# A change to a kernel

A Trainium2 kernel in raw Bass. Each change is traced through the code before it is run; then its result is given, and at the end why.

## The inputs

From the reference program:

~~~python
D_MODEL = 1024
BATCH = 1
SEQ = 256
DEPTH = 2
CTX_LEN = 256
GRID_W = 64
HEAD_DIM = 64
MIX_W = D_MODEL
A_HEADS = D_MODEL // (4 * HEAD_DIM)
A_DK = HEAD_DIM // 2
A_DV = HEAD_DIM
A_W = A_HEADS * HEAD_DIM
B_HEADS = 3 * D_MODEL // (8 * HEAD_DIM)
B_KV_HEADS = 2
B_W = B_HEADS * HEAD_DIM
B_KV_W = B_KV_HEADS * HEAD_DIM
C_HEADS = 3 * D_MODEL // (8 * HEAD_DIM)
C_W = C_HEADS * HEAD_DIM
WIN_H = 8
WIN_W = 16
Q_BLOCK = 128
ROPE_THETA = 10000.0
EPS = 1e-6
SPLIT_SIZES = (A_W, A_W, A_W, A_W, B_W, B_KV_W, B_KV_W, B_W, C_W, C_W, C_W, C_W)
IN_W = sum(SPLIT_SIZES)
N_MIXERS = 2
RMS_EPS = 1e-6
LN_EPS = 1e-5
GMLP_EXPAND = 2
GMLP_WIDTH = GMLP_EXPAND * D_MODEL
GMLP_CHUNK = 128
GMLP_GROUPS = 8
GMLP_GROUP_WIDTH = GMLP_WIDTH // GMLP_GROUPS
HEADS_PER_GROUP = D_MODEL // HEAD_DIM
DILATED_GROUPS = ((128, 1), (512, 4), (2048, 16))
N_DIL_GROUPS = len(DILATED_GROUPS)
ATTN_WIDTH = HEADS_PER_GROUP * HEAD_DIM
ATTN_BLOCK = 128
N_A_LAYERS = (DEPTH + 1) // 2
def setup_inputs(seed=0):
    out = dict(first_inputs(seed))
    for name, value in second_inputs(seed + 1).items():
        if name != "x":
            out[name + "_2"] = value
    return out
def setup_inputs(seed=0):
    import zlib
    import numpy as np
    out = dict(_drawn_inputs(seed))
    spreads = {}
    factors = {'norm_g': 4.282,
     'b_ada': 4.317,
     'diff_q_norm': 8.0,
     'diff_k_norm': 8.0,
     'lambda_q1': 5.256,
     'lambda_k1': 7.892,
     'lambda_q2': 8.0,
     'lambda_k2': 8.0,
     'diff_subln': 6.096,
     'gqa_q_norm': 8.0,
     'gqa_k_norm': 8.0,
     'nat_q_norm': 8.0,
     'nat_k_norm': 8.0,
     'nat_rpb': 8.0,
     'a_ln_b_2': 30.265,
     'norm_post_2': 4.885,
     'a_ln_g_2': 8.0,
     'a_b_s_2': 4.253}
    for name, (base, spread) in spreads.items():
        noise = np.random.default_rng([zlib.crc32(name.encode()), seed]).standard_normal(out[name].shape)
        drawn = base * np.exp(spread * noise) if base else spread * noise
        out[name] = jnp.asarray(drawn.astype(out[name].dtype))
    for name, factor in factors.items():
        out[name] = (out[name] * factor).astype(out[name].dtype)
    return out
~~~

## The kernel

This version passes the check below. Parts that the changes do not touch are left out, as marked.

~~~python
import math
from contextlib import ExitStack
import numpy as np
import concourse.bass as bass
from concourse import mybir
F32 = mybir.dt.float32
F32R = mybir.dt.float32r
ALU = mybir.AluOpType
ACT = mybir.ActivationFunctionType
AX = mybir.AxisListType.X
P = 128
D = 1024
SEQ = 256
KT = D // P
NC = 512
HD = 64
A_HEADS, B_HEADS, B_KV, C_HEADS = 4, 6, 2, 6
EPS = 1e-6
LN_EPS = 1e-5
NEG = -1e30
GRID_W, WIN_H, WIN_W = 64, 8, 16
# ... lines 22 to 33 left out
X_TILES, CTX_TILES = (0, 1), (2, 3)
# ... lines 35 to 40 left out
DIN_COLS = [2 * i for i in range(9)] + [18, 19] + [2 * i + 1 for i in range(9)]
GIN_COLS = [4, 5, 6, 7, 0, 1, 2, 3, 8, 9, 10, 11]
# ... lines 43 to 52 left out
    tt = FIRST_TURNED.get((c, n, k))
# ... lines 54 to 57 left out
    return ALL_TILES if ph in ("in0", "out0", "in1") else X_TILES
# ... lines 59 to 64 left out
RAW = 3
# ... lines 66 to 76 left out
PIECES = (first_pieces() + ada_pieces(1, (4, 5)) + pieces_of("out0") + pieces_of("in1")
# ... lines 78 to 131 left out
    if ph in FIRST_SCORES:
# ... lines 133 to 144 left out
    for i, tt in enumerate(tts):
# ... lines 146 to 161 left out
    def at(self, key):
        assert key not in self.found, (self.name, key)
        self.value += self.step
        self.found[key] = self.value
        return self.sem, self.step
    def seen(self, key):
        if self.known is None:
            return self.sem, self.step
        return self.sem, self.known[self.name][key]
def first_then_second_block(nc, a, out, known):
    counts = {}
    with ExitStack() as ctx:
# ... lines 174 to 221 left out
        y_out = region(14336, (2, D))
# ... lines 223 to 225 left out
        post_gain = x[:, 2, :]
# ... lines 227 to 244 left out
        SS, RS, NM, Z, RZ, NM1 = 0, 8, 12, 16, 224, 24
        DIFF_SS, DIFF_RS, LN_MV, LN_RS, POST_SS, POST_SUM, POST_RS = 32, 48, 64, 68, 70, 74, 76
# ... lines 247 to 250 left out
        def sm(col, n=1):
            return small[:, col:col + n]
# ... lines 253 to 260 left out
        start_loads = {n: sem(f"loaded_{n}", 16) for n in (
            "rows", "x", "ctx", "tab", "mask", "gains", "lambdas", "rpb", "gate_bias", "bias", "ln", "ws",
            "post", "dil_tab", "dil_mask")}
# ... lines 264 to 272 left out
        squares, rstd, normed = sem("squares"), sem("rstd"), sem("normed")
        tpose, scaled_v, scaled_a = sem("tpose"), sem("scaled_v"), sem("scaled_a")
        h_hi_made, h_lo_made = sem("h_hi_made"), sem("h_lo_made")
        projected = sem("projected")
# ... lines 277 to 279 left out
        values_kept = sem("values_kept")
        tabs_made = sem("tabs_made")
        out_scaled, added = sem("out_scaled"), sem("added")
# ... lines 283 to 288 left out
        post_sum, post_v = sem("post_sum"), sem("post_v")
        dil_rope, dil_heads_made = sem("dil_rope"), sem("dil_heads_made")
        def made_heads(u):
            if u[0] == "din":
                return dil_heads_made.seen(u)
            return (heads_made if roped(*u[1:]) else head_scaled).seen(u)
        def ada_whos(name, j):
            return (0,) if name == "ada1" and j >= 4 else (0, 1)
        def ada_used(p):
            return ada_vector.seen((*p, 1, ada_whos(*p[:2])[-1]))
        bank_for, last_in_bank = {}, {}
        def take(eng, bank, *use):
            if bank in last_in_bank:
                eng.wait_ge(*freed(last_in_bank[bank]))
            last_in_bank[bank] = use
            bank_for[use] = bank
            return banks[bank]
        def bank_of(*use):
            return banks[bank_for[use]]
        def freed(use):
            kind, rest = use[0], use[1:]
            if kind == "proj":
                return freed_by(*rest)
            if kind == "norm":
                _, ph, tt, half = use
                if ph == "in0":
                    return first_scaled(tt, half)
                return (scaled_v if half == 0 else scaled_a).seen((ph, tt))
            if kind == "y":
                return h_lo_made.seen(rest)
            if kind == "heads":
                return heads_turned.seen(rest)
            if kind == "spatial":
                return gated.seen(rest)
            if kind == "ws":
                return setup_a.seen("ws_turned" + str(rest[0]))
            if kind == "rows":
                return setup_v.seen("cols")
            if kind == "ada":
                return ada_kept.seen(rest)
            if kind == "ada_row":
                return ada_row_made.seen(rest[0])
            if kind == "score":
                return exps.seen(rest)
            if kind == "pT":
                return pT_a.seen(rest[0])
            if kind == "out":
                return y_made.seen(rest[0])
            if kind == "dscore":
                return row_max.seen(("dil", rest[0]))
            if kind == "dpT":
                return pT_a.seen(("dil", *rest))
            assert kind == "dout"
            return y_made.seen(("dil", rest[0]))
        def first_scaled(tt, half):
            return (scaled_a if tt % 2 else scaled_v).seen(("in0", tt, half))
        def freed_by(ph, c, tt):
            u = (ph, c, tt)
            if ph in ("out0", "out1"):
# ... lines 348 to 355 stand in the diff
            if pair == PROJ[ph][1] // 2 - 1:
                return projected.seen((ph, c, tiles_of(ph)[-1]))
            return piece_used.seen(p)
        def place_of(ph, kt):
            return (kt + 8) % 16 if ph == "gout" else kt + 8 if ph == "dout" else kt
        def k_tile(ph, c, kt):
            return (kt + 8) % 16 if ph == "gout" and c == 1 else kt
# ... lines 363 to 370 left out
        def head_span(ph, c, tt):
            if ph in ("in0", "in1") and c in CHUNK_HEADS:
                parts = [kept_columns(ph, c, tt, s[0], s[1]) for s in CHUNK_HEADS[c]]
                parts = [q for q in parts if q]
                return parts[0][0], sum(q[1] for q in parts)
            if ph == "din" and DIN_COLS[c] < 18 and (DIN_COLS[c] // 2) % 3 < 2:
                return 0, NC
# ... lines 378 to 394 left out
        def rope_product(eng, to, source, off, pitch, w, d, table):
            h = d // 2
            turned = bass.AP(source, off + h, [[pitch, P], [d, w // d], [-h, 2], [1, h]])
            return eng.tensor_tensor(to.rearrange("p (n a h) -> p n a h", a=2, h=h), turned,
                                     table.rearrange("p (a h) -> p a h", a=2).unsqueeze(1).broadcast_to([P, w // d, 2, h]),
                                     ALU.mult)
# ... lines 401 to 433 left out
        def weight_source(p):
            ph, c, pair = p
            if ph.startswith("ada"):
                src, col = a["w_ada"][int(ph[3])], c * NC
            elif ph in ("in0", "in1"):
                src, col = a["w_in"][int(ph[2])], c * NC
            elif ph in ("out0", "out1"):
                src, col = a["w_out"][int(ph[3])], c * NC
            elif ph == "gin":
                src, col = a["a_w_in_2"][0], GIN_COLS[c] * NC
            elif ph == "gout":
                src, col = a["a_w_out_2"][0], c * NC
                pair = k_tile(ph, c, 2 * pair) // 2
            elif ph == "din":
                src, col = a["b_w_in_2"][0], DIN_COLS[c] * NC
            else:
                src, col = a["b_w_out_2"][0], c * NC
            return src[pair * 2 * P:(pair + 1) * 2 * P, col:col + NC].rearrange("(k p) n -> p k n", p=P)
        @block.sync
        def _(sp):
# ... lines 454 to 465 left out
            for n, p in enumerate(PIECES):
                if n >= RAW:
                    was = PIECES[n - RAW]
                    if was[0].startswith("ada"):
                        sp.wait_ge(*ada_used(was))
                    else:
                        sp.wait_ge(*weights_hi.seen(was))
                        sp.wait_ge(*weights_lo.seen(was))
# ... lines 474 to 477 left out
                if n == 8:
                    sp.wait_ge(*projected.seen(("in0", 0, 3)))
# ... lines 480 to 489 left out
            for tt in X_TILES:
                for c in range(2):
                    sp.wait_ge(*added.seen(("dout", c, tt)))
                    sp.dma_start(o[tt][:, c * NC:(c + 1) * NC], x[:, tt, c * NC:(c + 1) * NC]).then_inc(*stored.at((tt, c)))
            sp.wait_ge(*stored.seen((1, 1)))
        @block.tensor
        def _(pe):
# ... lines 497 to 569 left out
            def product(ph, c, p, k, tt):
# ... lines 571 to 587 left out
                if last:
                    mm.then_inc(*projected.at((ph, c, tt)))
# ... lines 590 to 604 left out
            def project(ph, between=None, after_piece=None, chunk0=0):
# ... lines 606 to 670 left out
            def attention1(layer):
# ... lines 672 to 707 left out
                def attend(i):
                    u = units[i]
                    _, qt, kind, h = u
                    if h == 0 and qt == 0:
                        c = {"A": 1, "B": 3, "C": 6}[kind]
                        for tt in ALL_TILES:
                            pe.wait_ge(*values_kept.seen((ph, c, tt)))
# ... lines 715 to 743 left out
            def attention2():
# ... lines 745 to 777 left out
                def attend(i):
                    qt, h = units[i]
                    if h in (0, DIL_HEADS // 2) and qt == 0:
                        for c in ([8, 5, 2] if h == 0 else [19, 16, 13]):
                            for tt in X_TILES:
                                pe.wait_ge(*values_kept.seen(("din", c, tt)))
                    for part in range(qt + 1):
                        pe.wait_ge(*freed(("dpT", i, part)))
# ... lines 786 to 892 left out
        def _(act):
# ... lines 894 to 903 left out
            def square(ph, tt, half):
                act.activation(junk, x[:, tt, half * NC:(half + 1) * NC], ACT.Square, accum_out=sm(SS + 2 * tt + half)) \
                    .then_inc(*squares.at((ph, tt, half)))
                act.wait_ge(*squares.seen((ph, tt, half)))
            def norm_tile(ph, tt):
# ... lines 909 to 923 left out
                for half in range(2):
                    if half == 1:
                        act.wait_ge(*scaled_a.seen((ph, tt)))
                    act.activation(hT4(h_hi, ph, half * 4, tt), v[:, half * 512:(half + 1) * 512].rearrange("p (k t) -> p k t", k=4),
                                   ACT.Copy).then_inc(*h_hi_made.at((ph, tt, half)))
# ... lines 929 to 944 left out
            def y_part(ph, tt, q):
                act.wait_ge(*tpose.seen((ph, tt, q)))
                act.activation(hT4(h_hi, ph, q * 4, tt), bank_of("y", ph, tt, q)[:, :].rearrange("p (k t) -> p k t", k=4),
                               ACT.Copy).then_inc(*h_hi_made.at((ph, tt, q)))
            def process_in(ph, c, beside, turned):
                for tt in tiles_of(ph):
# ... lines 951 to 955 left out
                    act.wait_ge(*projected.seen(u))
# ... lines 957 to 976 left out
                    last.then_inc(*values_kept.at(u))
# ... lines 978 to 980 left out
            def square_heads(ph, c, k):
# ... lines 982 to 985 left out
                if span:
# ... lines 987 to 989 left out
                    act.wait_ge(*values_kept.seen(u))
                    a_, b_ = span[0], span[0] + span[1]
                    act.activation(sq[:, a_:b_], heads[u[2]][:, a_:b_], ACT.Square).then_inc(*head_sq.at(u))
            def turned_heads(ph, c, tt):
# ... lines 994 to 1017 left out
                act.activation(dst[:, tile0 + t0:tile0 + t0 + n, tt * P:(tt + 1) * P],
                               bank_of("heads", ph, c, tt)[:, t0 * P:(t0 + n) * P].rearrange("p (k t) -> p k t", k=n),
                               ACT.Copy).then_inc(*heads_turned.at((ph, c, tt)))
            def project(ph, process, after_piece=None, turns=None):
                pairs = PROJ[ph][1] // 2
                tts = tiles_of(ph)
                limit = SPLIT_AT[(ph, 0, 0)] + PROJ[ph][0] * pairs if ph == "in0" else len(SPLITS)
                for c in range(PROJ[ph][0] - (1 if FOLLOWING.get(ph) and pairs <= SPLIT else 0)):
                    for n in range(pairs):
                        p = (ph, c, n)
                        if ph in FOLLOWING and c == PROJ[ph][0] - 1 and n >= pairs - SPLIT:
                            continue
                        at = [turned_at(ph, c, n, k) for k in range(2)]
                        if at[0] and at[0][1] in tts:
                            turned_heads(ph, *at[0])
                        if after_piece:
                            after_piece((p, 0))
                        if ph in ("in0", "in1"):
                            square_heads(ph, c - 1, n + 2)
                        if turns:
                            turns(p)
                        if n < pairs - 1:
                            split_until(min(limit, SPLIT_AT[p] + SPLIT + 1))
                        if n < pairs - 1 and at[1] and at[1][1] in tts:
                            turned_heads(ph, *at[1])
                        if n < pairs - 1 or not after_piece:
                            if n == pairs - 1:
                                split_until(min(limit, SPLIT_AT[p] + SPLIT + (1 if ph in FOLLOWING else 0)))
                                process(ph, c)
                                split_until(min(limit, SPLIT_AT[p] + SPLIT + 1))
                        else:
                            process(ph, c, lambda: after_piece((p, 1)),
                                    lambda: turned_heads(ph, *at[1]) if at[1] and at[1][1] in tts else None)
                            split_until(min(limit, SPLIT_AT[p] + SPLIT + 1))
                            continue
                        if after_piece:
                            after_piece((p, 1))
            def attention1(layer):
# ... lines 1056 to 1079 left out
                def keep_turned(i):
# ... lines 1081 to 1085 left out
                    act.activation(pT[i % 2][:, k0:512], bank_of("pT", u)[:, k0:512], ACT.Copy).then_inc(*pT_a.at(u))
# ... lines 1087 to 1126 left out
            def first_h_hi(tt, half):
                act.wait_ge(*first_scaled(tt, half))
                act.activation(hT4(h_hi, "in0", half * 4, tt), first_vt[half][tt % 2].rearrange("p (k t) -> p k t", k=4),
                               ACT.Copy).then_inc(*h_hi_made.at(("in0", tt, half)))
            def first_scale(tt, half):
# ... lines 1132 to 1136 left out
                for i in range(4):
                    kt = 4 * half + i
                    ins = act.activation(first_vt[half][1][:, i * P:(i + 1) * P], bank_of("norm", "in0", tt, half)[:, i * P:(i + 1) * P],
# ... lines 1140 to 1154 left out
            for layer in range(2):
# ... lines 1156 to 1158 left out
                project(ph, lambda ph, c: None)
                for tt in tiles_of(following):
                    act.wait_ge(*added.seen((ph, 0, tt)))
                    square(following, tt, 0)
                def last_squares(tt):
                    if tt in tiles_of(following):
                        act.wait_ge(*added.seen((ph, 1, tt)))
# ... lines 1166 to 1169 left out
            def process_gin(ph, c):
                if c == 1:
                    for half in range(2):
                        act.wait_ge(*tpose.seen(("ws", half)))
                        act.activation(ws_T[:, half * 4:half * 4 + 4, :], bank_of("ws", half)[:, :].rearrange("p (g t) -> p g t", g=4),
                                       ACT.Copy).then_inc(*setup_a.at("ws_turned" + str(half)))
                for tt in X_TILES:
                    u = (ph, c, tt)
                    act.wait_ge(*projected.seen(u))
                    bank = bank_of("proj", *u)
                    if c < 4:
                        act.activation(gv[:, tt, c * NC:(c + 1) * NC], bank[:, :], ACT.Gelu).then_inc(*values_kept.at(u))
                    elif c < 8:
                        act.activation(gu[:, tt, (c - 4) * NC:(c - 3) * NC], bank[:, :], ACT.Gelu).then_inc(*values_kept.at(u))
                    else:
# ... lines 1185 to 1187 left out
                        act.activation(silu_z[j % 4], bank[:, :], ACT.Silu).then_inc(*values_kept.at(u))
            def gated_turns(p):
                if p in GATED_TURNS:
                    for tt in X_TILES:
                        y_part("gout", tt, GATED_TURNS[p])
            project("gin", process_gin, None, gated_turns)
            def post_tile(ph, c, tt):
# ... lines 1195 to 1202 stand in the diff
                act.activation(junk, bank[:, :], ACT.Square, accum_out=sm(POST_SS + 2 * tt + c)) \
                    .then_inc(*values_kept.at(u))
            def process_post(ph, c):
                for tt in X_TILES:
                    post_tile(ph, c, tt)
            def squares_after_post(tt):
                for half in range(2):
                    act.wait_ge(*added.seen(("gout", half, tt)))
                    square("din", tt, half)
            project("gout", process_post, None, gated_turns)
            end_of("gout", lambda tt: post_tile("gout", 1, tt), squares_after_post)
            def process_din(ph, c, beside, turned):
                col = DIN_COLS[c]
                for tt in X_TILES:
# ... lines 1217 to 1221 left out
                    act.wait_ge(*projected.seen(u))
                    src = bank_of("proj", *u)[:, :]
                    if col >= 18:
                        act.activation(dgate[:, tt, (col - 18) * NC:(col - 17) * NC], src, ACT.Silu).then_inc(*values_kept.at(u))
                    else:
                        act.activation(dvals[:, tt, col // 6, (col % 2) * NC:(col % 2 + 1) * NC], src, ACT.Copy) \
                            .then_inc(*values_kept.at(u))
# ... lines 1229 to 1233 left out
            def dil_keep(i):
                qt = dil_unit(i)[0]
                for part in range(qt + 1):
# ... lines 1237 to 1240 left out
                    act.activation(pT2[i % 2][:, lo:lo + n], bank_of("dpT", i, part)[:, 0:n], ACT.Copy).then_inc(*pT_a.at(("dil", i, part)))
            def dil_step(i):
# ... lines 1243 to 1248 left out
                if i in HALF_TURNED:
                    y_part("dout", HALF_TURNED[i], 0)
            project_with("din", process_din, (dil_step, len(steps_beside("din")), 32))
            for tt in X_TILES:
                y_part("dout", tt, 1)
            project("dout", process_post)
            process_post("dout", 1)
        @block.gpsimd
        def _(pool):
# ... lines 1258 to 1261 left out
                               pattern=[[-1, P]], channel_multiplier=1).then_inc(*setup_p.at("ident"))
            pool.memset(sm(POWER), -0.5).then_inc(*setup_p.at("power"))
            half = sm(POWER)
            def power(out_ap, in_ap, n, scale, eps, done, key):
                pool.tensor_scalar(out_ap, in_ap, scale, eps, ALU.mult, ALU.add).then_inc(*means.at((done.name, key)))
                pool.wait_ge(*means.seen((done.name, key)))
# ... lines 1268 to 1277 stand in the diff
            pool.dma_start(win_mask[:, :], a["window"]).then_inc(*start_loads["mask"].at(0))
            for layer in range(2):
                for name, col, n in (("diff_q_norm", 0, 32), ("diff_k_norm", 32, 32), ("gqa_q_norm", 64, 64),
                                     ("gqa_k_norm", 128, 64), ("nat_q_norm", 192, 64), ("nat_k_norm", 256, 64),
                                     ("diff_subln", SUBLN_AT, 64)):
                    pool.dma_start(gains[:, layer, col:col + n], a[name][layer:layer + 1, :].broadcast_to([P, n])) \
# ... lines 1284 to 1288 left out
            def bias_rows(k):
# ... lines 1290 to 1294 left out
                else:
                    pool.wait_ge(*projected.seen(BIAS_ROWS_AFTER[k]))
# ... lines 1297 to 1304 left out
            def load_bias(layer):
                for i in range(2):
                    pool.wait_ge(*bias_out[i].seen(GRID_W // SKEW_ROWS - 2 + i))
                for b in range(2):
                    for h in range(C_HEADS):
                        line = (layer * C_HEADS + h) * RPB_LINES + 1 - b
                        src = a["bias"][line:line + 6, :, WIN_W:WIN_W + GRID_W].rearrange("m q k -> q m k")
                        pool.dma_start(nat_bias[b * GRID_W:(b + 1) * GRID_W, h, :, :], src) \
                            .then_inc(*start_loads["bias"].at((layer, b, h)))
            def mask_bias(layer):
                pool.wait_ge(*start_loads["bias"].seen((layer, 1, C_HEADS - 1)))
                pool.wait_ge(*start_loads["mask"].seen(0))
                for h in range(C_HEADS):
                    ins = pool.tensor_tensor(nat_bias[:, h, :, :], nat_bias[:, h, :, :],
                                             win_mask[:, :].unsqueeze(1).broadcast_to([P, 6, GRID_W]), ALU.add)
                ins.then_inc(*bias_masked.at(layer))
            def make_tabs(layer):
                pool.wait_ge(*start_loads["tab"].seen(0))
                pool.wait_ge(*setup_v.seen("q_gains"))
                for tt in range(2):
                    for q in range(2):
                        for at, d, g in ((0, 32, 0), (32, 64, 64)):
# ... lines 1327 to 1330 left out
                            pool.tensor_tensor(o1.rearrange("p (a h) -> p a h", a=2), g.rearrange("p (a h) -> p a h", a=2),
                                               cos.unsqueeze(1).broadcast_to([P, 2, h]), ALU.mult)
                            pool.tensor_tensor(o2[:, 0:h], minus_sin, g[:, h:d], ALU.mult)
                            ins = pool.tensor_tensor(o2[:, h:d], sin, g[:, 0:h], ALU.mult)
                ins.then_inc(*tabs_made.at(layer))
            def process_in(ph, c, stages):
# ... lines 1337 to 1339 left out
                for k in stages:
                    if k < len(tts):
# ... lines 1342 to 1345 left out
                        power(rs_of(tts[k] % 2, n), ss_of(tts[k] % 2, n), n, 1.0 / d, EPS, head_rstd, u)
# ... lines 1347 to 1365 left out
            def diff_norm(layer):
                for qt in (ALL_TILES if layer == 0 else X_TILES):
                    pool.wait_ge(*y_made.seen((layer, qt, "A", A_HEADS - 1)))
                    pool.wait_ge(*diff_sum.seen((layer, qt, A_HEADS - 1)))
                    power(sm(DIFF_RS + 4 * qt, 4), sm(DIFF_SS + 4 * qt, 4), 4, 1.0 / HD, EPS, diff_rstd, (layer, qt))
                    y = gate[:, qt, 0:256].rearrange("p (h d) -> p h d", d=HD)
                    sub = gains[:, layer, SUBLN_AT:SUBLN_AT + HD].unsqueeze(1).broadcast_to([P, A_HEADS, HD])
                    pool.tensor_tensor(y, y, sub, ALU.mult).then_inc(*diff_normed.at((layer, qt, "gain")))
                    pool.wait_ge(*diff_normed.seen((layer, qt, "gain")))
                    pool.wait_ge(*diff_rstd.seen((layer, qt)))
                    pool.tensor_tensor(y, y, sm(DIFF_RS + 4 * qt, 4).unsqueeze(2).broadcast_to([P, A_HEADS, HD]), ALU.mult) \
# ... lines 1377 to 1394 left out
            pool.dma_start(post_gain, a["norm_post_2"][0:1, :].broadcast_to([P, D])).then_inc(*start_loads["post"].at(0))
# ... lines 1396 to 1401 left out
            for tt in X_TILES:
                pool.wait_ge(*stats.seen(("aggr", tt)))
                power(sm(LN_RS + tt), sm(LN_MV + 2 * tt + 1), 1, 1.0, LN_EPS, rstd, ("ln", tt))
                pool.wait_ge(*ln_v.seen((tt, "gain")))
                pool.tensor_tensor(gv[:, tt, :], gv[:, tt, :], ln_gb[:, 1, :], ALU.add).then_inc(*ln_p.at(tt))
            def post(ph):
# ... lines 1408 to 1418 stand in the diff
            pool.dma_start(post_gain, a["norm_post_2"][1:2, :].broadcast_to([P, D])).then_inc(*start_loads["post"].at(1))
            for c in range(20):
                for tt in X_TILES:
                    u = ("din", c, tt)
                    if head_span(*u):
                        pool.wait_ge(*dil_rope.seen(u))
                        t = heads[turn_slot(*u)]
                        pool.tensor_tensor(t, t, swapped[tt], ALU.add).then_inc(*dil_heads_made.at(u))
            post("dout")
        @block.vector
        def _(dve):
# ... lines 1430 to 1437 left out
            def ada_products(p):
# ... lines 1439 to 1445 left out
                for k in range(2):
                    for who in ada_whos(name, j):
                        to, w, c = ada_sums[:, who, :], raw[:, slot, k, :], cvec[:, 2 * pair + k, who:who + 1]
                        if pair == 0 and k == 0:
                            dve.tensor_scalar(to, w, c, None, ALU.mult).then_inc(*ada_vector.at((*p, k, who)))
                            continue
                        dve.wait_ge(*ada_vector.seen((*p, 0, who) if k else (name, j, pair - 1, 1, who)))
                        dve.scalar_tensor_tensor(to, w, c, to, ALU.mult, ALU.add).then_inc(*ada_vector.at((*p, k, who)))
            def ada_keep(name, j):
                layer = int(name[3])
                if j < 4:
                    b = 56 + 24 * layer + 4 * j
                    dve.wait_ge(*ada_summed.seen((name, j)))
                    dve.tensor_tensor(ada_cols[:, 4 * j:4 * j + 4, :], bank_of("ada", name, j)[:, 0:8].rearrange("p (k w) -> p k w", w=2),
                                      cols[:, b:b + 4].unsqueeze(2).broadcast_to([P, 4, 2]), ALU.add).then_inc(*ada_kept.at((name, j)))
                if j in (2, 3):
# ... lines 1462 to 1464 left out
                    dve.scalar_tensor_tensor(a_scale[:, k:k + 4, :], ada_cols[:, 8 + k:12 + k, :], 1.0, g, ALU.add, ALU.mult) \
                        .then_inc(*ada_scale_made.at((f"in{layer}", j - 2)))
                if j >= 4:
                    dve.wait_ge(*start_loads["gate_bias"].seen(2))
                    for who in ada_whos(name, j):
                        to = ada_gate[:, 2 * layer + who, (j - 4) * NC:(j - 3) * NC]
                        dve.wait_ge(*ada_summed.seen((name, j, who)))
                        dve.tensor_tensor(to, to, bank_of("ada", name, j, who)[:, :], ALU.add).then_inc(*ada_kept.at((name, j, who)))
            def normalise(ph, tt):
                dve.wait_ge(*rstd.seen((ph, tt)))
                if tt >= 2 and ph != "in0":
                    dve.wait_ge(*tpose.seen((ph, tt - 2, 1)))
                dve.tensor_scalar(first_xn[tt] if ph == "in0" else xn[tt % 2], x[:, tt, :], sm(RS + tt), None, ALU.mult).then_inc(*normed.at((ph, tt)))
            def norm_tile(ph, tt):
# ... lines 1479 to 1484 left out
                for i in range(4):
                    src, dst = bank_of("norm", ph, tt, 0)[:, i * P:(i + 1) * P], v[:, i * P:(i + 1) * P]
# ... lines 1487 to 1518 left out
            def y_part(ph, tt, q):
                dve.wait_ge(*h_hi_made.seen((ph, tt, q)))
                src = bank_of("y", ph, tt, q)[:, :].rearrange("p (k t) -> p k t", k=4)
                dve.tensor_tensor(hT4(h_lo, ph, q * 4, tt), src, hT4(h_hi, ph, q * 4, tt).bitcast(F32), ALU.subtract) \
                    .then_inc(*h_lo_made.at((ph, tt, q)))
            def project(ph, process, after_piece=None):
                pairs = PROJ[ph][1] // 2
                limit = SPLIT_AT[(ph, 0, 0)] + PROJ[ph][0] * pairs if ph == "in0" else len(SPLITS)
                for c in range(PROJ[ph][0] - (1 if FOLLOWING.get(ph) and pairs <= SPLIT else 0)):
                    for n in range(pairs):
                        p = (ph, c, n)
                        if ph in FOLLOWING and c == PROJ[ph][0] - 1 and n >= pairs - SPLIT:
                            continue
                        if after_piece:
                            after_piece((p, 0))
                        first_block = ph in ("in0", "in1")
                        if first_block:
                            process(ph, c - 1, (n + 2,), ("sum",) if n < pairs - 1 else ("sum", "finish"))
                        if p in ADA_READY:
                            ada_keep(*ADA_READY[p])
                        if after_piece:
                            after_piece((p, 1))
                        if first_block and c != 1 and n < pairs - 1:
                            process(ph, c - 1, (n + 2,), ("finish",))
                        if n < pairs - 1:
                            split_until(min(limit, SPLIT_AT[p] + SPLIT + 1))
                        if first_block and c == 1 and n < pairs - 1:
                            process(ph, c - 1, (n + 2,), ("finish",))
                        if p in ADA_BESIDE:
                            ada_products(ADA_BESIDE[p])
                        if n == pairs - 1:
                            split_until(min(limit, SPLIT_AT[p] + SPLIT + (1 if ph in FOLLOWING else 0)))
                            process(ph, c)
                            split_until(min(limit, SPLIT_AT[p] + SPLIT + 1))
# ... lines 1553 to 1598 left out
            def out_tile(ph, c, tt):
                u = (ph, c, tt)
                who = 2 if ph == "out1" else 0 if tt in X_TILES else 1
                dve.wait_ge(*projected.seen(u))
                dve.tensor_tensor(out_part[tt % 2], bank_of("proj", *u)[:, :], ada_gate[:, who, c * NC:(c + 1) * NC], ALU.mult) \
                    .then_inc(*out_scaled.at(u))
                dve.wait_ge(*out_scaled.seen(u))
                dve.tensor_tensor(x[:, tt, c * NC:(c + 1) * NC], x[:, tt, c * NC:(c + 1) * NC], out_part[tt % 2], ALU.add) \
                    .then_inc(*added.at(u))
# ... lines 1608 to 1610 left out
            def attention1(layer):
                units = units_of(layer)
                fill = fill_of(layer)
                def unit_max(u):
                    _, qt, kind, h = u
                    k0 = 0 if qt in X_TILES else 256
                    for m in range(2 if kind == "A" else 1):
# ... lines 1618 to 1620 left out
                        if kind == "C" and qt in X_TILES:
# ... lines 1622 to 1627 left out
                            dve.tensor_tensor_reduce(probs[n % 4][:, 0:256], bank[:, 0:256], near, -1.0, sm(NM1 + n % 4),
                                                     ALU.add, ALU.min, nm_col(u, m)).then_inc(*row_max.at((u, m)))
                        else:
                            dve.tensor_reduce(nm_col(u, m), bank[:, k0:512], AX, ALU.max, negate=True).then_inc(*row_max.at((u, m)))
                def weigh(u):
# ... lines 1633 to 1636 left out
                    if kind == "A":
# ... lines 1638 to 1642 left out
                        dve.tensor_scalar(sm(NM1 + 4), sm(RZ + n % 8 + 1), sm(NLAM + layer), z0, ALU.mult, ALU.mult).then_inc(*recips.at(u))
                        dve.wait_ge(*recips.seen(u))
                        p0, p1 = probs[n % 4][:, k0:512], probs[(n + 1) % 4][:, k0:512]
                        dve.scalar_tensor_tensor(p0, p1, sm(NM1 + 4), p0, ALU.mult, ALU.add).then_inc(*weighed.at(u))
                    elif kind == "C" and qt in X_TILES:
                        dve.wait_ge(*exps.seen((layer, n)))
                        dve.tensor_tensor(z_col(u, 0)[0], z_col(u, 0)[0], z_col(u, 0)[1], ALU.add).then_inc(*weighed.at(u))
# ... lines 1650 to 1689 left out
            def ada_keep_row(j):
# ... lines 1691 to 1694 left out
                dve.tensor_copy(ada_rows[at % 2], bank_of("ada_row", j)[:, :]).then_inc(*ada_row_made.at(j))
            dve.memset(cpad[:, :, :], 0.0).then_inc(*setup_v.at("cpad_zero"))
            dve.wait_ge(*setup_p.seen("ident"))
            dve.tensor_reduce(pick[:, :], ident[:, :].rearrange("p (g w) -> p w g", w=32)[:, 0:2, :], AX, ALU.add).then_inc(*setup_v.at("pick"))
            dve.wait_ge(*setup_t.seen("rows"))
            dve.tensor_copy(cols[:, :], bank_of("rows")[:, 0:ROWS]).then_inc(*setup_v.at("cols"))
# ... lines 1701 to 1764 left out
            for layer in range(2):
                for i in range(2):
                    ins = dve.tensor_tensor_reduce(st(5120 + 32 * (2 * layer + i), 32), lam[:, 2 * i, layer, :], lam[:, 2 * i + 1, layer, :],
                                                   1.0, 0.0, ALU.mult, ALU.add, sm(LAM_SUM + 2 * layer + i))
# ... lines 1769 to 1771 left out
            for layer in range(2):
# ... lines 1773 to 1776 left out
                dve.tensor_scalar(sm(NLAM + layer), sm(NLAM + layer), -lam_init, None, ALU.add).then_inc(*setup_v.at(("nlam", layer)))
            project_with("in0", process_in, attention1(0))
            y_part("out0", ALL_TILES[-1], 1)
            project("out0", process_out)
# ... lines 1781 to 1783 left out
            project("out1", process_out)
            end_of("out1", out_tile)
            def process_gin(ph, c):
                if c < 4:
                    for tt in X_TILES:
                        dve.wait_ge(*values_kept.seen((ph, c, tt)))
                        dve.bn_stats(sm(STATS + 24 * tt + 6 * c, 6), gv[:, tt, c * NC:(c + 1) * NC]).then_inc(*stats.at((c, tt)))
# ... lines 1791 to 1794 left out
                if 6 <= c <= 9:
                    j = c - 6
                    for tt in X_TILES:
                        dve.wait_ge(*spatial.seen((j, tt)))
                        for i in range(2):
                            g = 2 * j + i
                            bank = bank_of("spatial", j, tt)
                            u = gu[:, tt, g * 256:(g + 1) * 256]
                            ins = dve.scalar_tensor_tensor(u, bank[:, i * 256:(i + 1) * 256], cols[:, 48 + g:49 + g], u, ALU.add, ALU.mult)
                        ins.then_inc(*gated.at((j, tt)))
                if c >= 8:
                    for tt in X_TILES:
                        dve.wait_ge(*values_kept.seen((ph, c, tt)))
                        u = gu[:, tt, (c - 8) * NC:(c - 7) * NC]
                        dve.tensor_tensor(u, u, silu_z[((c - 8) * 2 + tt) % 4], ALU.mult).then_inc(*gated.at(("z", c - 8, tt)))
            def layer_norm(place):
                p, k = place
                if k and p in GATED_TURNS:
                    for tt in X_TILES:
                        y_part("gout", tt, GATED_TURNS[p])
                if p[:2] != ("gin", 4) or k == 0:
                    return
                tt = p[2] // 2
                if p[2] % 2 == 0:
                    dve.wait_ge(*rstd.seen(("ln", tt)))
                    dve.tensor_scalar(gv[:, tt, :], gv[:, tt, :], sm(LN_MV + 2 * tt), sm(LN_RS + tt), ALU.subtract, ALU.mult) \
                        .then_inc(*ln_v.at((tt, "scaled")))
                else:
                    dve.wait_ge(*start_loads["ln"].seen(1))
# ... lines 1824 to 1842 stand in the diff
            def process_din(ph, c):
                for tt in X_TILES:
                    u = (ph, c, tt)
                    if not head_span(*u):
                        continue
                    q = (DIN_COLS[c] // 2) % 3
                    bank = bank_of("proj", *u)
                    dve.wait_ge(*projected.seen(u))
# ... lines 1851 to 1854 left out
                    dve.tensor_tensor(heads[turn_slot(*u)].rearrange("p (n d) -> p n d", d=HD), bank[:, :].rearrange("p (n d) -> p n d", d=HD),
                                      tabs[:, t:t + HD].unsqueeze(1).broadcast_to([P, 8, HD]), ALU.mult)
# ... lines 1857 to 1859 left out
                    rope_product(dve, swapped[tt], bank, 0, 512, NC, HD, tabs[:, t + HD:t + 2 * HD]).then_inc(*dil_rope.at(u))
            def dil_max(i):
# ... lines 1862 to 1868 left out
                bank = bank_of("dscore", i, 0)
                if qt == 0:
                    dve.tensor_tensor_reduce(to[:, 0:384].rearrange("p (g k) -> p g k", g=3), bank[:, 0:384].rearrange("p (g k) -> p g k", g=3),
                                             mask, -1.0, -NEG, ALU.add, ALU.min, sm(DNM + i % 4)).then_inc(*row_max.at(("dil", i)))
                else:
                    dve.tensor_tensor_reduce(to[:, 0:512].rearrange("p (g k) -> p g k", g=2), bank[:, 0:512].rearrange("p (g k) -> p g k", g=2),
                                             mask[:, 0:2, :], -1.0, -NEG, ALU.add, ALU.min, sm(NM1)).then_inc(*row_max.at(("dil", i, 0)))
                    dve.wait_ge(*row_max.seen(("dil", i, 0)))
                    dve.tensor_tensor_reduce(to[:, 512:768], bank_of("dscore", i, 1)[:, 0:256], mask[:, 2, :], -1.0, sm(NM1), ALU.add, ALU.min,
                                             sm(DNM + i % 4)).then_inc(*row_max.at(("dil", i)))
            def dil_step(i):
# ... lines 1880 to 1884 left out
                if j >= 0:
# ... lines 1886 to 1889 left out
                    dve.wait_ge(*attended.seen(("dil", j)))
                    g = dgate[:, qt, h * HD:(h + 1) * HD]
                    dve.scalar_tensor_tensor(g, bank_of("dout", j)[:, h % 2 * HD:(h % 2 + 1) * HD], sm(DRZ + j % 4), g, ALU.mult, ALU.mult) \
                        .then_inc(*y_made.at(("dil", j)))
                if i in HALF_TURNED:
                    y_part("dout", HALF_TURNED[i], 0)
# ... lines 1896 to 1902 stand in the diff
_INS = ['x', 'c', 'ctx', 'c_ctx', 'norm_g', 'w_ada', 'b_ada', 'w_in', 'w_out', 'diff_q_norm', 'diff_k_norm',
        'lambda_q1', 'lambda_k1', 'lambda_q2', 'lambda_k2', 'diff_subln', 'gqa_q_norm', 'gqa_k_norm', 'nat_q_norm',
        'nat_k_norm', 'nat_rpb', 'norm_pre_2', 'norm_post_2', 'a_w_in_2', 'a_ln_g_2', 'a_ln_b_2', 'a_w_s_2',
        'a_b_s_2', 'a_w_out_2', 'b_w_in_2', 'b_w_out_2']
def _constants():
    t = np.arange(SEQ)
# ... lines 1909 to 1930 left out
def kernel(**inputs):
# ... lines 1932 to 1935 left out
    def build(known):
        nc = _bacc.Bacc("TRN2", target_bir_lowering=False, num_devices=1)
        a = {n[3:-5]: nc.dram_tensor(n, v.shape, F32, kind="ExternalInput").ap() for n, v in arrays.items()}
        a["bias"] = nc.dram_tensor("bias", (2 * C_HEADS * RPB_LINES, GRID_W, BIAS_W), F32).ap()
        out = nc.dram_tensor("out_0_dram", (1, SEQ, D), F32, kind="ExternalOutput").ap()
# ... lines 1941 to 1945 left out
~~~

## The check

Each version is built for the chip and then run in the instruction-level simulator with its race detector on. The run must end, and the outputs must be finite and agree with the reference within bounds. A version can fail by a data race, a semaphore race, a deadlock, NaN or inf, wrong values, a read of memory that it has not written, or a refusal by the build. The simulator fills memory that was never written with NaN and refuses most reads of bytes that still belong to an earlier tile.

## Change 1, to the kernel above

~~~diff
--- before.py
+++ after.py
@@ -348,8 +348,8 @@
                 return out_scaled.seen(u)
             if ph == "din" and head_span(*u):
                 return dil_rope.seen(u)
-            if ph in ("gout", "dout") and c == 1:
-                return post_v.seen((ph, tt, 1))
+            if ph in ("gout", "dout"):
+                return post_v.seen(u)
             return values_kept.seen(u)
         def used_last(p):
             ph, c, pair = p
@@ -1195,8 +1195,6 @@
                 u = (ph, c, tt)
                 act.wait_ge(*projected.seen(u))
                 bank = bank_of("proj", *u)
-                if c == 0:
-                    act.activation(y_out[:, tt, 0:NC], bank[:, :], ACT.Copy)
                 prev = (ph, c, tt - 1) if tt else (ph, c - 1, 1)
                 if prev[1] >= 0:
                     act.wait_ge(*values_kept.seen(prev))
@@ -1268,10 +1266,13 @@
                 pool.tensor_tensor(out_ap, out_ap, half.broadcast_to([P, n]), ALU.pow).then_inc(*done.at(key))
             def norm(ph, tiles=None):
                 for tt in tiles or tiles_of(ph):
+                    pool.wait_ge(*squares.seen((ph, tt, 0)))
+                    pool.tensor_scalar(sm(RS + tt), sm(SS + 2 * tt), 1.0 / D, EPS, ALU.mult, ALU.add).then_inc(*rstd.at((ph, tt, "half")))
                     pool.wait_ge(*squares.seen((ph, tt, 1)))
-                    pool.tensor_tensor(sm(RS + tt), sm(SS + 2 * tt), sm(SS + 2 * tt + 1), ALU.add).then_inc(*rstd.at((ph, tt, "sum")))
-                    pool.wait_ge(*rstd.seen((ph, tt, "sum")))
-                    power(sm(RS + tt), sm(RS + tt), 1, 1.0 / D, EPS, rstd, (ph, tt))
+                    pool.wait_ge(*rstd.seen((ph, tt, "half")))
+                    pool.tensor_scalar(sm(RS + tt), sm(SS + 2 * tt + 1), 1.0 / D, sm(RS + tt), ALU.mult, ALU.add).then_inc(*rstd.at((ph, tt, "mean")))
+                    pool.wait_ge(*rstd.seen((ph, tt, "mean")))
+                    pool.tensor_tensor(sm(RS + tt), sm(RS + tt), half, ALU.pow).then_inc(*rstd.at((ph, tt)))
             norm("in0")
             pool.wait_ge(*ada_landed[("ada0", 3, 3)].seen(("ada0", 3, 3)))
             pool.dma_start(base_tab[:, :, :, :], a["rope_1"].rearrange("(t p) a d -> p t a d", p=P)).then_inc(*start_loads["tab"].at(0))
@@ -1408,11 +1409,15 @@
                 for tt in X_TILES:
                     if ph == "gout" and tt:
                         norm("din", (0,))
+                    pool.wait_ge(*values_kept.seen((ph, 0, tt)))
+                    pool.tensor_scalar(sm(POST_SUM + tt), sm(POST_SS + 2 * tt), 1.0 / D, EPS, ALU.mult, ALU.add) \
+                        .then_inc(*post_sum.at((ph, tt, "half")))
                     pool.wait_ge(*values_kept.seen((ph, 1, tt)))
-                    pool.tensor_tensor(sm(POST_SUM + tt), sm(POST_SS + 2 * tt), sm(POST_SS + 2 * tt + 1), ALU.add) \
+                    pool.wait_ge(*post_sum.seen((ph, tt, "half")))
+                    pool.tensor_scalar(sm(POST_RS + tt), sm(POST_SS + 2 * tt + 1), 1.0 / D, sm(POST_SUM + tt), ALU.mult, ALU.add) \
                         .then_inc(*post_sum.at((ph, tt)))
                     pool.wait_ge(*post_sum.seen((ph, tt)))
-                    power(sm(POST_RS + tt), sm(POST_SUM + tt), 1, 1.0 / D, EPS, rstd, (ph, tt))
+                    pool.tensor_tensor(sm(POST_RS + tt), sm(POST_RS + tt), half, ALU.pow).then_inc(*rstd.at((ph, tt)))
             post("gout")
             norm("din", (1,))
             pool.wait_ge(*added.seen(("gout", 1, 1)))
@@ -1824,19 +1829,24 @@
                     dve.wait_ge(*ln_v.seen((tt, "scaled")))
                     dve.tensor_tensor(gv[:, tt, :], gv[:, tt, :], ln_gb[:, 0, :], ALU.mult).then_inc(*ln_v.at((tt, "gain")))
             project("gin", process_gin, layer_norm)
+            def post_weighted(ph, c, tt):
+                u = (ph, c, tt)
+                at = slice(c * NC, (c + 1) * NC)
+                dve.wait_ge(*start_loads["post"].seen(0 if ph == "gout" else 1))
+                dve.wait_ge(*values_kept.seen(u))
+                dve.tensor_tensor(y_out[:, tt, at], bank_of("proj", *u)[:, :], post_gain[:, at], ALU.mult).then_inc(*post_v.at(u))
             def post_tile(ph, c, tt):
-                if c == 0:
-                    return
-                dve.wait_ge(*start_loads["post"].seen(0 if ph == "gout" else 1))
+                post_weighted(ph, c, tt)
                 dve.wait_ge(*rstd.seen((ph, tt)))
                 for half in range(2):
                     at = slice(half * NC, (half + 1) * NC)
-                    src = bank_of("proj", ph, 1, tt)[:, :] if half else y_out[:, tt, at]
-                    dve.scalar_tensor_tensor(y_out[:, tt, at], src, sm(POST_RS + tt), post_gain[:, at], ALU.mult, ALU.mult) \
-                        .then_inc(*post_v.at((ph, tt, half)))
-                    dve.wait_ge(*post_v.seen((ph, tt, half)))
-                    dve.tensor_tensor(x[:, tt, at], x[:, tt, at], y_out[:, tt, at], ALU.add).then_inc(*added.at((ph, half, tt)))
-            project("gout", lambda ph, c: None, layer_norm)
+                    dve.wait_ge(*post_v.seen((ph, half, tt)))
+                    dve.scalar_tensor_tensor(x[:, tt, at], y_out[:, tt, at], sm(POST_RS + tt), x[:, tt, at], ALU.mult, ALU.add) \
+                        .then_inc(*added.at((ph, half, tt)))
+            def first_half(ph, c):
+                for tt in X_TILES if c == 0 else ():
+                    post_weighted(ph, c, tt)
+            project("gout", first_half, layer_norm)
             end_of("gout", post_tile)
             dve.wait_ge(*start_loads["dil_tab"].seen(0))
             dve.wait_ge(*start_loads["dil_mask"].seen(0))
@@ -1896,7 +1906,7 @@
             project_with("din", process_din, (dil_step, len(steps_beside("din")), 32))
             for tt in X_TILES:
                 y_part("dout", tt, 1)
-            project("dout", lambda ph, c: None)
+            project("dout", first_half)
             for tt in X_TILES:
                 post_tile("dout", 1, tt)
     return {name: c.found for name, c in counts.items()}
~~~

### Trace

1. The diff in order.
 - `freed_by`: both chunks of gout and dout are now freed by `post_v.seen(u)`.
 - ACT `post_tile`: the copy of chunk 0 from PSUM to `y_out` goes; the Square into `junk` and POST_SS stays.
 - Pool `norm`: three instructions on `sm(RS + tt)`, with `rstd` keys "half", "mean" and (ph, tt).
 - Pool `post`: the same shape over POST_SUM and POST_RS, with a new early wait on `values_kept` of chunk 0.
 - DVE: `post_weighted` writes `y_out` = bank * gain; `post_tile` then computes x = y_out * rs + x; `first_half` handles chunk 0 inside `project`.

2. Key shapes. `post_v.at(u)` uses (ph, c, tt). `first_half` runs for c = 0 and gives (gout,0,0), (gout,0,1); for c = 1 its loop is empty. `post_tile` through `end_of` gives (gout,1,0), (gout,1,1). Could `end_of` also call it with c = 0, now that the early return is gone? `end_of("out1", out_tile)` uses the same helper, and `out_tile` for c = 0 belongs to `process_out`; a second call would trip `assert key not in self.found`. For dout the calls are explicit, `post_tile("dout", 1, tt)`. Each key occurs once, so the counts run 1 to 8. The new wait `post_v.seen((ph, half, tt))` matches the (ph, c, tt) order.

3. Chunk 0 PSUM banks. ACT waits `projected`, squares the bank, then increments `values_kept.at(u)`. DVE waits `values_kept.seen(u)` before reading `bank_of("proj", *u)`. The two readers of one bank are therefore ordered, which matters because the Trainium skill's PSUM page counts even ScalarE reads against VectorE reads in one bank and quadrant as a collision. The next PE owner waits `post_v.seen(u)`, increased by the DVE read itself. ACT's read precedes that through `values_kept`. Chunk 1 has the same chain.

4. Can the new release for chunk 0 hang PE? In DVE `project`, at n = 7 of chunk 0, `split_until(...)` comes first, covering splits beyond piece 7, then `process(ph, c)`. `first_half` waits on the post load and `values_kept` of (gout,0,0) and (gout,0,1). ACT reaches `process_post` at its own n = 7, also after its splits. PE needs only pieces 0 to 7 for those projections, and their lo parts have been issued. The `y_part` calls of chunk 0 stand in `after_piece`, ahead of `first_half` on DVE and ahead of `process` on ACT. No edge goes back.

5. The post gain. `post_gain` is `x[:, 2, :]`. Load 0 is issued by Pool before the layer-norm loop, which gout's chunk 0 needs anyway, so DVE's earlier wait at 16 can be met. Load 1 follows `pool.wait_ge(*added.seen(("gout", 1, 1)))`. The last gain read, (gout,1,1), increments `post_v`, is waited on by DVE, and precedes that `added`. So the overwrite is ordered and no wait for 16 remains open. For dout, chunk 0 waits load 1 at 32, issued before the Pool's din loop.

6. `y_out` storage. The region at 14336 may overlap other names in left-out lines. Formerly ACT wrote half 0 just after `projected.seen(u)`. Now DVE writes it after `values_kept.seen(u)`, which lies later on the same chain and covers ACT's earlier work. Half 1 used to be written after `rstd`; now it is written after `values_kept` of chunk 1. Could something else still use half 1 then? Half 0 of the same region is already in use one chunk earlier; an overlap that involves half 1 alone cannot be seen, but PE has by then completed all of that tile's products. The last read of `y_out` increments `added`, as before.

7. DVE hazards. `post_weighted` writes `y_out`; `post_tile` waits on `post_v` of each half before its read. x is updated in place in one instruction, which increments `added.at((ph, half, tt))` in the old order (0,0), (1,0), (0,1), (1,1). One PSUM tensor input in the first operation and none in the second is legal.

8. Pool `norm` values. RS = SS0/1024 + 1e-6, then SS1/1024 + RS, then pow with -0.5. That equals the old mean plus EPS. Each read of RS follows a wait on the preceding key. The output and pointer scalar share one column per partition; a one-element instruction needs its scalar before it can write. Each Q7 core works on its own partitions. The mix of an immediate and a [P, 1] scalar has the form a scalar operand takes; the Trainium skill gives no rule against it on GpSimd.

9. Is the earlier write of RS safe? "half" now waits only `squares.seen((ph, tt, 0))`. The old reader is `normalise` of the previous norm phase on DVE. In a following phase, ACT's square 0 waits `added.seen((ph, 0, tt))`, and that addition used projections whose inputs came from that normalised tile. For din, `square("din", tt, 0)` waits `added` of gout in the same way. The write is behind the reader. SS0 is written by the awaited square; square 1 writes a different column.

10. Semaphore `rstd`. Pool alone increments it, three times per norm tile, with waits between dependent steps, and final key (ph, tt) keeps its place last. A DVE wait for (ph, tt) cannot be met by "mean". `post_sum` has "half" then (ph, tt), both produced and awaited on Pool.

11. Pool `post`. Tile 0 waits `values_kept` for (gout,0,0), then (gout,1,0). Tile 1 first runs `norm("din", (0,))`, needing squares of din tile 0, which need `added` of tile 0 only. DVE may sit at `rstd` for (din,0) meanwhile, having already finished tile 0. No cycle. POST_RS is rewritten in dout after `added` (gout,1,1), so its DVE readers are finished. The name `half` in Pool is `sm(POWER)`, and neither `norm` nor `post` rebinds it.

12. Arithmetic of post: (bank * gain) * rs + x is the former product reordered, with only rounding differences; the sum of squares still comes from the raw bank.

13. Weighing: no fault has been found. The riskiest new access is DVE's read of the chunk 0 bank and its write into `y_out`, closed by `dve.wait_ge(*values_kept.seen(u))` on one side and `return post_v.seen(u)` on the other. Residual doubt lies in the left-out region overlaps and the mixed scalar form on GpSimd. The forecast is a pass.

Verdict before the run: it passes the check (chance of passing: 86 in 100).

### Result

The version passed the check. It also gave the right result on a Trainium2 chip.

## Why change 1 passed

A near version failed with a data race:

~~~text
PsumBankConflict: PSUM bank conflict (core 0): DVE READ(bank2) and the earlier Activation READ(bank2) both use PSUM bank 2, partitions 0-31, and nothing orders them: the earlier instruction is Activation instruction #688 and engine DVE is only synchronized with Activation instructions through #687.
Prior Instruction I-9553 : ACT Activation wait:S[projected]>=93 out=[dt.float32@stage_set+4096:[[6144, 128], [1, 512]], dt.float32@small_set+70:[[252, 128], [1, 1]]] in=[dt.float32@bank2_set:[[512, 128], [1, 512]], 0, 1, 0] func=ActivationFunctionType.Square  update:S[values_kept]++1
[cut]
~~~

From that version to this one:

~~~diff
--- before.py
+++ after.py
@@ -300,8 +300,5 @@
         def take(eng, bank, *use):
             if bank in last_in_bank:
-                was = last_in_bank[bank]
-                eng.wait_ge(*freed(was))
-                if was[0] == "proj" and was[1] in ("gout", "dout"):
-                    eng.wait_ge(*values_kept.seen(was[1:]))
+                eng.wait_ge(*freed(last_in_bank[bank]))
             last_in_bank[bank] = use
             bank_for[use] = bank
@@ -1837,5 +1834,5 @@
                 at = slice(c * NC, (c + 1) * NC)
                 dve.wait_ge(*start_loads["post"].seen(0 if ph == "gout" else 1))
-                dve.wait_ge(*projected.seen(u))
+                dve.wait_ge(*values_kept.seen(u))
                 dve.tensor_tensor(y_out[:, tt, at], bank_of("proj", *u)[:, :], post_gain[:, at], ALU.mult).then_inc(*post_v.at(u))
             def post_tile(ph, c, tt):
~~~

The easiest place to break is the bank of a gout or dout projection, which now has two readers: ACT's `ACT.Square` and DVE's multiply in `post_weighted`. The deciding rule stands in the message and on the Trainium skill's PSUM page: two engines may not touch one bank and quadrant at once, reads included. What keeps it right is `dve.wait_ge(*values_kept.seen(u))`. ACT's Square waits `projected.seen(u)` and itself increments `values_kept.at(u)`, so DVE starts only after ACT's read is complete. DVE's read then increments `post_v.at(u)`, and `freed_by` returns `post_v.seen(u)`, so the bank's next owner follows both readers.

The near version waited `projected.seen(u)` on DVE instead. Both engines were then released by the same matmul. The message shows I-9553, the Square with accumulator at `small_set+70`. That is POST_SS + 0, so tile 0 of chunk 0. It reads bank2 as Activation instruction #688, while DVE is synchronized only through #687. The DVE instruction is not printed in full; it is likely the `tensor_tensor` of `post_weighted` for the same tile and chunk.

The trace in hindsight. The forecast was right. Step 3 decided it: the order projected, Square, `values_kept`, DVE read, `post_v` is the one that the near version lacked. Step 4 is false in one detail: "The `y_part` calls of chunk 0 stand in `after_piece`" holds for DVE's `layer_norm`, but ACT passes None for `after_piece` and makes them in `gated_turns`, called as `turns(p)`. They still precede `process`. The counts recompute: eight `post_v` keys, post loads at 16 and 32, eight pieces per gout chunk. Steps 2 and 4 leaned on the left-out `end_of` and `split_until`, step 6 on the left-out regions. The pass settles those doubts for the simulator, and the build accepted step 8's mixed immediate and pointer scalar on Pool; the chip's right result agrees.

To carry over. When a change makes VectorE read a PSUM bank that ScalarE also reads, check that the second reader waits on the first reader's own completion and not only on the matmul's, and that the bank's release follows both.
